# A change to a kernel

A Trainium2 kernel in raw Bass. Each change is traced through the code before it is run; then its result is given, and at the end why.

## The inputs

From the reference program:

~~~python
D_MODEL = 1024
BATCH = 1
SEQ = 512
DEPTH = 1
HEAD_DIM = 64
RWKV_WIDTH = D_MODEL // 2
RWKV_HEADS = RWKV_WIDTH // HEAD_DIM
DECAY_LORA = 64
ICLR_LORA = 64
RWKV_GN_EPS = 64e-5
NSA_WIDTH = D_MODEL // 4
NSA_HEADS = NSA_WIDTH // HEAD_DIM
N_BRANCH = 3
CMP_BLOCK = 32
CMP_STRIDE = 16
SEL_BLOCK = 64
SEL_TOPK = 16
WINDOW = 512
MEM_LEN = 256
MEM_WIDTH = D_MODEL // 4
MEM_HEADS = 4
MEM_HEAD_DIM = MEM_WIDTH // MEM_HEADS
MIX_WIDTH = RWKV_WIDTH + NSA_WIDTH + MEM_WIDTH
ROPE_THETA = 500000.0
ROPE_DIM = HEAD_DIM // 4
Q_BLOCK = 128
NORM_EPS = 1e-6
NEG_INF = -1e30
FORCE_SCORE = 1e4
RWKV_SIZES = (RWKV_WIDTH, RWKV_WIDTH, RWKV_WIDTH, RWKV_WIDTH, DECAY_LORA, ICLR_LORA)
NSA_SIZES = (NSA_WIDTH, NSA_WIDTH, NSA_HEADS * N_BRANCH) + (HEAD_DIM,) * 6
MEM_SIZES = (MEM_WIDTH, MEM_WIDTH)
RWKV_COLS = sum(RWKV_SIZES)
NSA_COLS = sum(NSA_SIZES)
MEM_COLS = sum(MEM_SIZES)
IN_COLS = RWKV_COLS + NSA_COLS + MEM_COLS
DEPTH_2 = 2
CHUNK = 64
QBLOCK = 128
EPS = 1e-6
SB_DH = 64
def setup_inputs(seed=0):
    out = dict(first_inputs(seed))
    for name, value in second_inputs(seed + 1).items():
        if name != "x":
            out[name + "_2"] = value
    return out
def setup_inputs(seed=0):
    import zlib
    import numpy as np
    out = dict(_drawn_inputs(seed))
    spreads = {}
    factors = {'rwkv_w_up': 8.0,
     'rwkv_k_k': 3.803,
     'rwkv_ln_w': 3.191,
     'rwkv_ln_b': 6.769,
     'nsa_gate_b': 4.463,
     'nsa_out_g': 2.962,
     'mem_out_g': 2.835,
     'ev_norm_2': 3.02,
     'diff_lq1_2': 8.0,
     'diff_subln_2': 5.265,
     'mla_g_cq_2': 8.0,
     'mla_g_ckv_2': 8.0,
     'od_norm_2': 6.231,
     'xa_norm_2': 8.0,
     'xa_mem_norm_2': 8.0,
     'final_norm_2': 2.845}
    for name, (base, spread) in spreads.items():
        noise = np.random.default_rng([zlib.crc32(name.encode()), seed]).standard_normal(out[name].shape)
        drawn = base * np.exp(spread * noise) if base else spread * noise
        out[name] = jnp.asarray(drawn.astype(out[name].dtype))
    for name, factor in factors.items():
        out[name] = (out[name] * factor).astype(out[name].dtype)
    return out
~~~

## The kernel

This version passes the check below. Parts that the changes do not touch are left out, as marked.

~~~python
from contextlib import ExitStack
from itertools import zip_longest
import concourse.bass as bass
from concourse import mybir
F32 = mybir.dt.float32
F32R = mybir.dt.float32r
ALU = mybir.AluOpType
ACT = mybir.ActivationFunctionType
AX = mybir.AxisListType.X
P = 128
T = 512
ND = 8
# ... lines 13 to 22 left out
CCOLS = [("ident", 128), ("ones", 128), ("blk", 128), ("ntri", 128), ("nones", 128), ("causal", 128),
# ... lines 24 to 31 left out
COFF, CN = offsets(CCOLS)
class Counts:
    def __init__(self, sems, banks):
        self.sems, self.banks = sems, banks
        self.at, self.release = {}, {}
# ... lines 37 to 44 left out
    def tell(self, eng, *key, frees=None):
        self.n[eng] += 1
        self.at[eng, key] = self.n[eng]
        if frees is not None:
            self.release[frees] = (eng, key)
        return self.sems[eng], 1
    def also(self, eng, *key):
        self.at[eng, key] = self.n[eng]
    def done(self, eng, *key):
        return self.sems[eng], 0 if self.counting else self.at[eng, key]
    def own(self, eng):
        return self.sems[eng], self.n[eng]
# ... lines 57 to 74 left out
    def bank(self, *key):
        return self.banks[self.where[key]]
    def unit(self, name, u):
# ... lines 78 to 105 left out
    return ap.unsqueeze(1).to_broadcast([128, n, ap.shape[1]])
def mm(pe, out, lhsT, rhs, start, stop):
# ... lines 108 to 114 stand in the diff
        a.wait_ge(*K.done("pe", "unit", u - 3))
    a.activation(M.wr[u % 3][:, 0:1024], M.raw[u % 4], ACT.Copy).then_inc(*K.tell("act", "hi", u))
# ... lines 117 to 129 left out
def dense(K, M, pe, key, name, unit, hi, lo, nk=8, m=(0, 128), n=T, wk=0, fresh=None, same=None, last=True):
# ... lines 131 to 143 left out
        done = mm(pe, out, w_lo, hi[k], False, k == nk - 1)
# ... lines 145 to 148 left out
def split_hi(K, M, a, name, i, src, hi, gcol, width=T):
    a.activation(hi, src, ACT.Copy, scale=gcol).then_inc(*K.tell("act", *name, "hi", i))
# ... lines 151 to 154 left out
def square(K, a, name, i, src, acc, tmp, scale=1.0):
# ... lines 156 to 163 left out
def stats_tensor(K, M, pe, name, acc, n=T, last=7, ones="ones"):
# ... lines 165 to 174 left out
    K.table = "log"
def rsqrt(K, a, name, dst, src, scale, bias, frees):
    log_table(K, a)
    a.activation(dst, src, ACT.Ln, bias=bias, scale=scale).then_inc(*K.tell("act", *name, "ln", frees=frees))
    a.wait_ge(*K.own("act"))
    a.activation(dst, dst, ACT.Exp, scale=-0.5).then_inc(*K.tell("act", *name, "R"))
def stats_scalar(K, M, a, name, R, d, n=T):
    a.wait_ge(*K.done("pe", *name, "ss"))
    rsqrt(K, a, name, R, K.bank(*name, "ss")[:, 0:n], 1.0 / d, M.PV("eps6"), (*name, "ss"))
def tanh(K, a, out, in_, scale=1.0, bias=0.0):
    K.table = "exp"
    return a.activation(out, in_, ACT.Tanh, scale=scale, bias=bias)
def evac(K, M, v, key, dst, R, m=128, scale=None):
    v.wait_ge(*K.done("pe", *key))
    v.wait_ge(*K.own("dve"))
    if scale is not None:
        v.scalar_tensor_tensor(out=dst, in0=K.bank(*key)[0:m, 0:dst.shape[1]], scalar=scale, in1=R, op0=ALU.mult,
                               op1=ALU.mult).then_inc(*K.tell("dve", *key, frees=key))
        return
    v.tensor_tensor(dst, K.bank(*key)[0:m, 0:dst.shape[1]], R, ALU.mult).then_inc(
        *K.tell("dve", *key, frees=key))
def turn_tensor(K, M, pe, key, src, m=128):
# ... lines 197 to 200 left out
        done = tr(pe, M, b[:, j * m:j * m + m], src[0:m, j * 128:j * 128 + 128])
    done.then_inc(*K.tell("pe", *key, "t"))
def turn_scalar(K, a, key, dst, m=128):
    a.wait_ge(*K.done("pe", *key, "t"))
    a.activation(dst, K.bank(*key, "t")[:, 0:4 * m], ACT.Copy).then_inc(
        *K.tell("act", *key, "t", frees=(*key, "t")))
class Item:
# ... lines 208 to 216 stand in the diff
        if len(self.heads) * nk <= T:
            return tiles[n % 2][0][:, hh * nk:hh * nk + nk]
        return tiles[n % 2][hh][:, 0:nk]
    def banks(self, n):
        return [self.heads] if len(self.heads) * self.items[n].nk <= T else [[hh] for hh in self.heads]
def head_tensor(K, M, pe, h):
    end = len(h.items)
    for step in range(end + 2):
# ... lines 225 to 239 left out
        if n >= 0:
# ... lines 241 to 248 left out
            cs = slice(item.i * 128, item.i * 128 + 128)
            for j in range(item.nk // 128):
                for hh in h.heads:
                    pt = h.place(h.pt, n, hh)
# ... lines 253 to 258 left out
        if 0 <= n < end:
            nk = h.items[n].nk
            pe.wait_ge(*K.done("dve", *h.key, "pr", n))
            for g, group in enumerate(h.banks(n)):
                b = K.take(*h.key, "t", n, g)
                pe.wait_ge(*K.clear(*h.key, "t", n, g))
                for z, hh in enumerate(group):
                    pr = h.place(h.pr, n, hh)
                    for j in range(0, nk, 128):
# ... lines 268 to 273 stand in the diff
        n = step - 1
        if 0 <= n < end:
            item, st = h.items[n], h.st[n % 2]
# ... lines 277 to 283 left out
            for hh in h.heads:
                pr = h.place(h.pr, n, hh)
                v.tensor_scalar(pr, pr, st[:, 6 + hh:7 + hh], None, ALU.mult).then_inc(
                    *K.tell("dve", *h.key, "pr", n))
        n = step
        if n < end:
# ... lines 290 to 306 stand in the diff
    for step in range(end + 2):
        n = step
        if n < end:
            nk, st = h.items[n].nk, h.st[n % 2]
            a.wait_ge(*K.done("dve", *h.key, "nmax", n))
            if n >= 2:
# ... lines 313 to 319 stand in the diff
            nk = h.items[n].nk
            if n >= 2:
                a.wait_ge(*K.done("pe", *h.key, "pv", n - 2))
            for g, group in enumerate(h.banks(n)):
                a.wait_ge(*K.done("pe", *h.key, "t", n, g))
                dst = h.pt[n % 2][0][:, 0:len(group) * nk] if len(group) > 1 else h.place(h.pt, n, group[0])
                a.activation(dst, K.bank(*h.key, "t", n, g)[:, 0:len(group) * nk], ACT.Copy).then_inc(
                    *K.tell("act", *h.key, "pt", n, frees=(*h.key, "t", n, g)))
        yield
def silu_scalar(K, a, key, src, tmp):
    a.wait_ge(*K.done("dve", *key))
    tanh(K, a, tmp, src, scale=0.5).then_inc(*K.tell("act", *key, "th"))
# ... lines 332 to 352 left out
def memory_split_scalar(K, M, a, name, mem, gname, hi, acc, tmp, which=range(ND)):
# ... lines 354 to 357 left out
def memory_split_vector(K, M, v, name, mem, gname, hi, lo, acc, tmp, which=range(ND)):
# ... lines 359 to 361 left out
def memory_tensor(K, M, pe, name, wname, n, hi, lo, acc, tmp):
    first = True
    for a in range(0, n, 2):
        for u in (a, a + 1):
# ... lines 366 to 368 left out
            first = False
# ... lines 370 to 393 left out
def memory_scalar(K, M, a, name, n, vap, R):
    first = True
    for a0 in range(0, n, 2):
        for u in (a0, a0 + 1):
# ... lines 398 to 400 left out
            first = False
            yield
        for u in (a0, a0 + 1):
# ... lines 404 to 406 left out
            a.wait_ge(*K.done("pe", *name, "vt", u))
            a.activation(vap(0, u), b[:, 0:128], ACT.Copy).then_inc(*K.tell("act", *name, "vt0", u))
            a.activation(vap(1, u), b[:, 128:256], ACT.Copy).then_inc(
                *K.tell("act", *name, "vt", u, frees=(*name, "vt", u)))
# ... lines 411 to 416 stand in the diff
def start_vector(K, M, v):
    g = M.first
    v.wait_ge(*K.landed("cst", 2))
# ... lines 420 to 427 left out
    v.tensor_scalar(M.omm, M.PV("mu", 0, 17), -1.0, 1.0, ALU.mult, ALU.add).then_inc(*K.tell("dve", "omm"))
# ... lines 429 to 432 left out
def start_scalar(K, M, a):
    g = M.first
    a.wait_ge(*K.landed("cst", 2))
    for i in range(ND):
        a.wait_ge(*K.landed(f"x{i}", 1))
        split_hi(K, M, a, N0, i, M.X[i], M.hi[0][i], M.PV("norm_in_g", i))
        if i == 1:
# ... lines 440 to 445 stand in the diff
    yield
    yield from memory_tensor(K, M, pe, M0, "w_mem_kv", 2, g.mem_hi, g.mem_lo, g.mem_acc, g.mem_vtmp)
def first_memory_vector(K, M, v):
    g = M.first
# ... lines 450 to 487 left out
def half(x):
    return slice(x * 64, x * 64 + 64)
def masks_vector(K, M, v):
    v.wait_ge(*K.landed("rm", 3))
    for tile in M.lm2:
        masks = r3(tile, 4)
# ... lines 494 to 500 stand in the diff
        for h in range(2):
# ... lines 502 to 517 left out
        done = mm(pe, K.bank(*k, "ti", h)[half(q), c * 64:c * 64 + 64], L.KR(c, 0)[half(h), half(q)],
                  L.a[half(h), at:at + 64], c == 0, True)
# ... lines 520 to 555 left out
        done = mm(pe, K.bank(*k, "th", h)[half(h), at:at + 64], L.Xt[half(h), at:at + 64],
                  L.Z[half(h), q * 256 + c * 64:q * 256 + c * 64 + 64], c == 0 and q == 0, True)
# ... lines 558 to 572 left out
        done = tr(pe, M, b[:, c * 128:c * 128 + 128], L.TH[:, c * 128:c * 128 + 128])
# ... lines 574 to 696 left out
        cs = slice(c * 128, c * 128 + 128)
# ... lines 698 to 749 left out
    k, sh, st = ("rw", i), M.first, L.st
# ... lines 751 to 772 left out
        cs = slice(c * 128, c * 128 + 128)
# ... lines 774 to 801 left out
    for half, base in enumerate((L.kr0, L.kr1)):
# ... lines 803 to 854 left out
def rwkv_scalar(K, M, a, i, L):
    k, st = ("rw", i), L.st
# ... lines 857 to 862 left out
    for name, x, bias in (("w", L.sg, M.w0h), ("a", L.a, M.a0h)):
# ... lines 864 to 870 left out
    a.activation(L.Sx, L.Sx, ACT.Exp, scale=-DECAY_C).then_inc(*K.tell("act", *k, "Ex"))
    a.activation(L.sg, L.S, ACT.Exp, scale=DECAY_C).then_inc(*K.tell("act", *k, "E2"))
    a.wait_ge(*K.own("act"))
    a.activation(L.S, L.S, ACT.Exp, scale=-DECAY_C).then_inc(*K.tell("act", *k, "E"))
# ... lines 875 to 878 left out
    a.activation(L.tmp, L.tmp, ACT.Exp, scale=-0.5).then_inc(*K.tell("act", *k, "kn"))
# ... lines 880 to 884 left out
    for name, dst, scale in (("vt", L.vt, 1.0), ("kt", L.kt, 1.0), ("bt", L.bt, -1.0)):
# ... lines 886 to 890 left out
    for c in range(4):
        cs = slice(c * 128, c * 128 + 128)
# ... lines 893 to 916 left out
def rope_vector(K, v, key, src, dst, cos, sin, tmp, made=None):
# ... lines 918 to 926 left out
def nsa_tensor(K, M, pe):
# ... lines 928 to 942 left out
    before = None
    for key, u, src in (("q0", 17, s.q[0]), ("q1", 18, s.q[1]), ("ks", 24, s.ks), ("kw", 25, s.kw), ("vsw", 26, s.tmp2)):
# ... lines 945 to 952 left out
        before = (key,), "rot_n", src, K.done("dve", key)
# ... lines 954 to 963 left out
    for h in range(4):
        hp = slice((h % 2) * 64, (h % 2) * 64 + 64)
# ... lines 966 to 973 left out
def nsa_vector(K, M, v):
    s, R = M.nsa, M.first.R
# ... lines 976 to 979 left out
    for half in range(2):
# ... lines 981 to 992 left out
    before = None
    for key, src, dst in (("q0", s.q[0], s.qr[0]), ("q1", s.q[1], s.qr[1]), ("ks", s.ks, s.ks), ("kw", s.kw, s.kw),
# ... lines 995 to 1004 left out
        before = (key,), src, dst
        weight_lo(K, M, v)
# ... lines 1007 to 1012 stand in the diff
    v.wait_ge(*K.done("act", "gl", "t"))
    for tt in range(4):
        v.tensor_tensor(gl3[:, tt, :], gl3[:, tt, :], M.PV("gate_b", 0, 12), ALU.add).then_inc(
            *K.tell("dve", "gl", "bias"))
# ... lines 1017 to 1021 left out
    v.wait_ge(*K.landed("cmask", 1))
    v.wait_ge(*K.done("pe", "cs"))
    for h in range(4):
        v.tensor_tensor(cp3[:, h * 4:h * 4 + 4, :], bv[h % 2][:, h * 4:h * 4 + 4, :], cma, ALU.add).then_inc(
# ... lines 1026 to 1053 left out
def nsa_scalar(K, M, a):
# ... lines 1055 to 1060 left out
    for key in ("q0", "q1", "ks", "kw", "vsw"):
# ... lines 1062 to 1072 left out
    a.wait_ge(*K.done("dve", "cs", "sub"))
    a.activation(cp3, cp3, ACT.Exp, scale=0.125).then_inc(*K.tell("act", "cs", "e"))
    yield
    yield
def nsa_heads(M, z):
# ... lines 1078 to 1081 left out
    items = []
    for br, k in enumerate((s.ks, s.kw)):
        for i in range(4):
            items.append(Item(i, i * 128 + 128,
                              [[(s.qr[z][hp, i * 128:i * 128 + 128], k[hp, 0:i * 128 + 128])] for hp in rows],
# ... lines 1087 to 1093 stand in the diff
    K.take("nsao", z, bank=6)
    pe.wait_ge(*K.done("dve", "cp"))
    for hh in range(2):
# ... lines 1097 to 1105 left out
    for hh in range(2):
# ... lines 1107 to 1130 left out
    for hh in range(2):
# ... lines 1132 to 1145 left out
def mem_heads(M, z):
    s = M.memh
    rows = [slice(0, 64), slice(64, 128)]
# ... lines 1149 to 1155 stand in the diff
    yield
    K.take("memo", z, bank=7)
# ... lines 1158 to 1161 left out
    block_norm_tensor(K, M, pe, ("memy", z), s.pr[1][0])
    yield
    yield
# ... lines 1165 to 1171 stand in the diff
    v.tensor_copy(y, K.bank("memo", z)).then_inc(*K.tell("dve", "memo", z, frees=("memo", z)))
    weight_lo(K, M, v)
    evac(K, M, v, ("mgt", z), s.q, M.first.R)
# ... lines 1175 to 1196 left out
def first_layer(rwkv, nsa, heads, memory, mem, then=()):
# ... lines 1198 to 1210 left out
class Next:
    def __init__(self, name, gname, hi, lo):
        self.name, self.gname, self.hi, self.lo = name, gname, hi, lo
def residual_tensor(K, M, pe, key, wname, u0, hi, lo, fresh=None):
    for u in range(ND):
        dense(K, M, pe, (*key, u), wname, u0 + u, hi, lo, fresh=fresh if u == 0 else None)
def residual_vector(K, M, v, key, nxt=None, squares=None):
# ... lines 1218 to 1226 left out
def residual_scalar(K, M, a, key, nxt=None, squares=None):
# ... lines 1228 to 1266 left out
def factors_scalar(K, M, a):
# ... lines 1268 to 1270 left out
    a.activation(g.t, g.t, ACT.Ln, bias=M.PV("eps6"), scale=1.0 / 1024).then_inc(*K.tell("act", *EV, "ln"))
    a.wait_ge(*K.own("act"))
    a.activation(g.t, g.t, ACT.Exp, scale=-0.5).then_inc(*K.tell("act", *EV, "r"))
# ... lines 1274 to 1284 stand in the diff
        dense(K, M, pe, (*k, n), "ev_w_in", u, hi, lo)
# ... lines 1286 to 1289 left out
    for step in range(6):
        i = step
        if i < 4:
            nk = (i + 1) * 128
# ... lines 1294 to 1312 left out
        if 0 <= i < 4:
            b = K.take(*k, "t", i)
            pe.wait_ge(*K.clear(*k, "t", i))
            pe.wait_ge(*K.done("dve", *k, "pr", i))
# ... lines 1317 to 1323 left out
    mm(pe, b, M.C("ones"), L.sq, True, True).then_inc(*K.tell("pe", *k, "ss"))
    yield
# ... lines 1326 to 1335 stand in the diff
        i = step - 1
        if 0 <= i < 4:
            nk, st, pr = (i + 1) * 128, L.st[i % 2], L.pr[i % 2]
# ... lines 1339 to 1342 left out
            v.tensor_scalar(pr[:, 0:nk], pr[:, 0:nk], st[:, 4:5], None, ALU.mult).then_inc(
                *K.tell("dve", *k, "p1", i))
            v.wait_ge(*K.own("dve"))
            v.scalar_tensor_tensor(out=pr[:, 0:nk], in0=L.pr2[:, 0:nk], scalar=st[:, 5:6], in1=pr[:, 0:nk],
                                   op0=ALU.mult, op1=ALU.add).then_inc(*K.tell("dve", *k, "pr", i))
        i = step
        if i < 4:
# ... lines 1350 to 1364 stand in the diff
        yield
    yield
    v.wait_ge(*K.done("act", *k, "ss", "R"))
    v.scalar_tensor_tensor(out=M.Y[h], in0=M.Y[h], scalar=M.ls[:, 5:6], in1=L.sq, op0=ALU.mult,
                           op1=ALU.mult).then_inc(*K.tell("dve", "Y", 1, h))
    yield
def diff_scalar(K, M, a, h, L):
# ... lines 1372 to 1376 left out
    for step in range(6):
        i = step
        if i < 4:
            nk, st = (i + 1) * 128, L.st[i % 2]
            if i >= 1:
                a.wait_ge(*K.done("dve", *k, "pr", i - 1))
            a.wait_ge(*K.done("dve", *k, "nmax", i))
            if i >= 2:
# ... lines 1385 to 1391 stand in the diff
            nk = (i + 1) * 128
# ... lines 1393 to 1395 left out
            a.activation(L.pt[i % 2][:, 0:nk], K.bank(*k, "t", i)[:, 0:nk], ACT.Copy).then_inc(
                *K.tell("act", *k, "pt", i, frees=(*k, "t", i)))
        if step == 5:
            a.wait_ge(*K.done("dve", *k, "o"))
            a.activation(L.sq, M.Y[h], ACT.Square).then_inc(*K.tell("act", *k, "sq"))
# ... lines 1401 to 1407 left out
    stats_tensor(K, M, pe, name, M.acc, last=n - 1)
def mla_tensor(K, M, pe):
# ... lines 1410 to 1418 left out
    stats_tensor(K, M, pe, MQ, M.acc, last=1)
# ... lines 1420 to 1422 left out
    stats_tensor(K, M, pe, MK, M.acc, last=0)
# ... lines 1424 to 1426 left out
    unit = None
    for m in range(6):
        if m == 0:
            pe.wait_ge(*K.done("dve", *MQ, "lo", 1))
        unit = dense(K, M, pe, ("uq", m), "uq", m // 4, q_hi, q_lo, nk=2, wk=m % 4 * 2,
# ... lines 1432 to 1436 left out
    unit = None
    for h in range(4):
        if h == 0:
            pe.wait_ge(*K.done("dve", *MK, "lo", 0))
        unit = dense(K, M, pe, ("ukn", h), "ukv", 0, k_hi, k_lo, nk=1, wk=h, same=unit, last=False)
# ... lines 1442 to 1444 left out
        pe.wait_ge(*K.clear("ukv", h, "t"))
        pe.wait_ge(*K.done("act", "ukv", h))
        for j in range(4):
            done = tr(pe, M, b[:, j * 128:j * 128 + 128], s.pr[h % 2][:, j * 128:j * 128 + 128])
        done.then_inc(*K.tell("pe", "ukv", h, "t"))
        yield
def low_vector(K, M, v, name, n, gname, c, hi, lo):
    v.wait_ge(*K.done("act", *name, "R"))
    for i in range(n):
        v.scalar_tensor_tensor(out=c[i], in0=c[i], scalar=M.PV(gname, i), in1=M.even.R, op0=ALU.mult,
                               op1=ALU.mult).then_inc(*K.tell("dve", *name, "c", i))
    for i in range(n):
        v.wait_ge(*K.done("act", *name, "hi", i))
# ... lines 1458 to 1463 stand in the diff
    rope_vector(K, v, ("kr",), s.kr, s.kr, s.cos, s.sin, s.pr[0])
    yield
    for n, u in enumerate((12, 13)):
        project(K, M, v, ("low", u), s.kn[n])
# ... lines 1468 to 1494 left out
def mla_scalar(K, M, a):
# ... lines 1496 to 1513 left out
    for m in range(6):
# ... lines 1515 to 1517 left out
        dst = M.Y[4 + m] if m < 4 else s.qrp[m - 4]
# ... lines 1519 to 1522 left out
    for h in range(4):
# ... lines 1524 to 1528 left out
        a.activation(s.kn[h], K.bank("ukn", h), ACT.Copy).then_inc(*K.tell("act", "ukn", h, frees=("ukn", h)))
        a.wait_ge(*K.done("pe", "ukv", h))
        a.activation(s.pr[h % 2], K.bank("ukv", h), ACT.Copy).then_inc(*K.tell("act", "ukv", h, frees=("ukv", h)))
        yield
        a.wait_ge(*K.done("pe", "ukv", h, "t"))
        a.activation(s.vn[h], K.bank("ukv", h, "t"), ACT.Copy).then_inc(
            *K.tell("act", "ukv", h, "t", frees=("ukv", h, "t")))
        yield
def mla_head(M, h, L):
    s = M.even
    hp = slice((h % 2) * 64, (h % 2) * 64 + 64)
    v3 = r3(s.vn[h], 4)
    items = [Item(i, i * 128 + 128,
                  [[(M.Y[4 + h][:, i * 128:i * 128 + 128], s.kn[h][:, 0:i * 128 + 128]),
# ... lines 1543 to 1549 stand in the diff
def mla_head_vector(K, M, v, h, L):
    yield from head_vector(K, M, v, mla_head(M, h, L))
def mla_head_scalar(K, M, a, h, L):
    for n, _ in enumerate(head_scalar(K, M, a, mla_head(M, h, L))):
        if n == 5:
            a.wait_ge(*K.done("pe", "ml", h, "pv", 3))
            a.activation(M.Y[4 + h], K.bank("mlo", h), ACT.Copy).then_inc(*K.tell("act", "Y", 1, 4 + h, frees=("mlo", h)))
        yield
def even_layer(M, mla, head, diff):
    A, B, C = M.even.lanes
# ... lines 1560 to 1563 left out
        yield
def cross_head(M, n, h, L):
# ... lines 1566 to 1572 stand in the diff
        dense(K, M, pe, ("xq", n, h, z), f"wq{n}", 2 * h + z, M.hi[r], M.lo[r], fresh=fresh if z == 0 else None)
        if fresh is not None and z == 0:
            stats_tensor(K, M, pe, fresh, M.acc)
def queries_vector(K, M, v, n, h, fresh=None):
    for z in range(2):
# ... lines 1578 to 1584 stand in the diff
        if fresh is not None and z == 0:
            stats_scalar(K, M, a, fresh, M.R, 1024)
# ... lines 1587 to 1632 left out
def cross_layer(M, keys, head):
    A, B = M.cross.lanes
# ... lines 1635 to 1644 left out
def mlp_vector(K, M, v, n, r, nxt, squares=None):
# ... lines 1646 to 1660 left out
def mlp_scalar(K, M, a, n, r, nxt, squares=None):
# ... lines 1662 to 1680 left out
def sb_tensor(K, M, pe, z, L, r):
# ... lines 1682 to 1692 left out
    for j in (3, 2, 1, 0):
        q0, n = j * 128, T - j * 128
        for hh in range(2):
            hp = slice(hh * 64, hh * 64 + 64)
            b = K.take(*k, "s", j, hh)
# ... lines 1698 to 1704 stand in the diff
    pe.wait_ge(*K.clear(*k, "o"))
    pe.wait_ge(*K.done("act", *k, "v", "t"))
    pe.wait_ge(*K.done("act", *k, "aw", 0, 1))
    for j in range(4):
        for hh in range(2):
# ... lines 1710 to 1713 left out
def sb_sums_tensor(K, M, pe, z, L):
# ... lines 1715 to 1717 left out
    for j in (3, 2, 1, 0):
        n = T - j * 128
# ... lines 1720 to 1726 stand in the diff
                mm(pe, b[:, at:n], M.nones, sb_parts(L.hi, hh, i), False, False)
                mm(pe, b[:, at:n], M.nones, sb_parts(L.lo, hh, i), False, False)
            mm(pe, b[:, 0:n], M.ntri, sb_parts(L.hi, hh, j), False, False)
            mm(pe, b[:, 0:n], M.ntri, sb_parts(L.lo, hh, j), False, True).then_inc(*K.tell("pe", *k, "c", j, hh))
        yield
    yield
def sb_vector(K, M, v, z, L):
# ... lines 1734 to 1737 left out
    evac(K, M, v, (*k, "q"), L.q, M.R, scale=0.125)
    yield
    for n, dst in (("k", L.k), ("v", L.w[3])):
        weight_lo(K, M, v)
# ... lines 1742 to 1751 stand in the diff
def sb_softplus_vector(K, M, v, z, L):
# ... lines 1753 to 1755 left out
    for j in (3, 2, 1, 0):
        n = T - j * 128
        for hh in range(2):
            v.wait_ge(*K.done("act", *k, "ln", j, hh))
            v.scalar_tensor_tensor(out=sb_parts(L.hi, hh, j), in0=K.bank(*k, "s", j, hh)[:, 0:n], scalar=0.0,
                                   in1=sb_parts(L.w, hh, j), op0=ALU.max, op1=ALU.add).then_inc(
                *K.tell("dve", *k, "hi", j, hh))
        for hh in range(2):
# ... lines 1764 to 1767 left out
        for hh in range(2):
            v.wait_ge(*K.done("dve", *k, "rest", j, hh))
            v.tensor_tensor(sb_parts(L.lo, hh, j), sb_parts(L.rest, hh, j), sb_parts(L.w, hh, j),
                            ALU.add).then_inc(*K.tell("dve", *k, "lo", j, hh))
# ... lines 1772 to 1774 left out
def sb_scalar(K, M, a, z, L):
    k = ("sb", z)
# ... lines 1777 to 1783 stand in the diff
    weight_hi(K, M, a)
    yield
    turn_scalar(K, a, (*k, "v"), L.v)
    for j in (3, 2, 1, 0):
# ... lines 1788 to 1794 stand in the diff
            log_table(K, a)
            a.wait_ge(*K.own("act"))
            a.activation(sp, sp, ACT.Ln, bias=M.PV("one")).then_inc(*K.tell("act", *k, "ln", j, hh))
# ... lines 1798 to 1807 left out
        for hh in range(2):
# ... lines 1809 to 1815 left out
def sb_layer(M, main, behind):
    A, B, C = M.sb.lanes
# ... lines 1818 to 1896 left out
def load(K, s, name, dst, src):
    s.dma_start(dst, src).then_inc(*K.sent(name))
def sync_program(K, M, s, dram):
    load(K, s, "cst", M.pv, dram["pvec"])
    for n, (name, u) in enumerate(K.units):
# ... lines 1902 to 1924 left out
        if (name, u) == ("w_out", 2):
            s.wait_ge(*K.done("pe", "rw", 1, "var"))
            for i in range(ND):
                load(K, s, f"x{i}", M.X[i], dram["xT"][i])
        if (name, u) == ("w_out", 5):
            s.wait_ge(*K.done("dve", "r0", 0))
# ... lines 1931 to 1937 stand in the diff
            s.wait_ge(*K.done("dve", "r1" if name == "ev_w_out" else "r4", 0))
            for i in range(ND):
                load(K, s, f"mem{i}", M.cross.mem[i], dram["mem2T"][i])
# ... lines 1941 to 1947 left out
def build(nc, dram):
    with ExitStack() as ctx:
        def sb(name, cols, dt=F32):
            return ctx.enter_context(nc.sbuf_tensor(name, [P, cols], dt))[:, :]
        M = Memory()
        cst_at = fence_address(nc.sbuf_base)
        M.cst, M.pv, omm, st = sb("cst", CN), sb("pv", PN), sb("omm", 40), [sb(f"st{i}", 66) for i in range(16)]
        M.raw = [sb(f"raw{i}", 1024) for i in range(4)]
        M.wr = [sb(f"wr{i}", 2048, F32R) for i in range(3)]
        at = fence_address(nc.sbuf_base)
        sb("tiles", (TILES + 32) * T + 16)
        def tile(name, n, dt=F32):
            return nc.alloc_sbuf_tensor_at(name, [P, T], dt, offset=at + n * T * 4)[:, :]
# ... lines 1961 to 1966 left out
        M.C = lambda name: M.cst[:, COFF[name][0]:COFF[name][0] + COFF[name][1]]
        M.PV = lambda name, i=0, n=1: M.pv[:, POFF[name][0] + i:POFF[name][0] + i + n]
        M.omm, M.w0h, M.a0h, M.ls = omm[:, 0:17], omm[:, 17:21], omm[:, 21:25], omm[:, 25:31]
        M.two = omm[:, 31:39]
        M.X, M.Y = tiles("X", 0, 8), tiles("Y", 8, 8)
        M.hi = [[tile(f"hi{r}_{i}", plain(r, i), F32R) for i in range(ND)] for r in range(2)]
        M.lo = [[tile(f"lo{r}_{i}", plain(r, 8 + i), F32R) for i in range(ND)] for r in range(2)]
        M.mem_hi, M.mem_lo = [halves(x[0:4]) for x in M.hi], [halves(x[0:4]) for x in M.lo]
        M.R, M.acc, M.sq = tile("R", 16), tile("acc", 17), tiles("sq", 18, 2)
        M.by_dve = [(0, i) for i in range(8)] + [(1, i) for i in range(4)]
        g = M.first = Memory()
        g.R, g.m512, M.lm2, g.lora, g.wdad = M.R, tile("m512", 17), tiles("lm", 18, 2), tile("lora", 20), tile("wdad", 21)
        g.lm = lambda l: M.lm2[l // 4][:, l % 4 * 128:l % 4 * 128 + 64]
        g.eye = M.lm2[0][:, 64:128]
# ... lines 1981 to 1990 left out
        def pair_tiles(name, n, g_at, xf, s4, y, stats, after=None):
# ... lines 1992 to 2005 left out
        A = [pair_tiles(f"ra{i}_", [*range(22, 32), 33, 35], 32, 33, range(0, 8), i, st[0]) for i in range(2)]
        late = ("rw", 3, "pg")
        B = pair_tiles("rb_", [plain(1, 8 + i) for i in range(8)] + [36, 37, 42, 38], 39, 20,
                       [plain(0, i) for i in range(8)], 2, st[1], late)
        C = pair_tiles("rc_", [plain(1, i) for i in range(8)] + [40, 41, 43, 44], 45, 42,
                       [plain(0, 8 + i) for i in range(8)], 3, st[12], late)
        M.rwkv, M.before = [*A, B, C], [None, 0, None, None]
# ... lines 2013 to 2018 stand in the diff
        s.tmp, s.tmp2 = tile("nsa_tmp", plain(1, 14)), tile("nsa_tmp2", plain(1, 15))
        s.kexp = nc.alloc_sbuf_tensor_at("nsa_kexp", [P, 2 * T], F32, offset=at + plain(1, 2) * T * 4)[:, :]
        s.sq, s.pr = s.tmp2, [tiles("nsa_pra", 38, 2), tiles("nsa_prb", 40, 2)]
        s.pt = [tiles("nsa_pta", 42, 2), [tile("nsa_ptb0", plain(1, 0)), tile("nsa_ptb1", plain(1, 1))]]
        s.h, s.kc, s.vc, s.gl, s.sc, s.st = st[2:4], st[4], st[5], st[6], st[7], st[8:10]
        s = M.memh = Memory()
        s.q, s.st = tile("mem_q", plain(1, 9)), st[10:12]
        s.pr, s.pt = [[x] for x in tiles("mem_pr", plain(1, 10), 2)], [[x] for x in tiles("mem_pt", plain(1, 12), 2)]
        s = M.between = Memory()
        s.R, s.t, s.acc, s.sq = tile("r", 31), tile("rt", 30), tile("facc", 32), tiles("fsq", 33, 2)
# ... lines 2029 to 2035 stand in the diff
        A, B, C = s.lanes = Memory(), Memory(), Memory()
        A.pr, A.pt, A.st, A.bank = s.pr, [s.cos, s.sin], st[0:2], 5
        for L, name, at_, bank in ((B, "db_", list(range(39, 46)) + [plain(0, 3)], 6),
                                   (C, "dc_", [plain(0, i) for i in (4, 5, 6, 7, 11, 12, 13, 14)], 7)):
            L.q, L.k, L.v, L.pr2 = (tile(name + n, at_[i]) for i, n in enumerate(("q", "k", "v", "p2")))
            L.pr, L.pt = [[tile(f"{name}{n}{i}", at_[j + i]) for i in range(2)] for n, j in (("pr", 4), ("pt", 6))]
# ... lines 2042 to 2044 left out
        s.mem, s.acc, s.sq = halves(tiles("mem", 20, 4)), tile("macc", 32)[:, 0:256], [t[:, 0:256] for t in tiles("msq", 33, 2)]
        kt, vt = tiles("kt", 24, 4), tiles("vt", 28, 4)
        s.kap = lambda u: kt[u // 2][:, u % 2 * 256:u % 2 * 256 + 256]
        s.vap = lambda mt, u: vt[mt * 2 + u // 4][:, u % 4 * 128:u % 4 * 128 + 128]
        s.vtmp, s.R = tiles("mv", 35, 2), tile("mR", 37)[:, 0:256]
        s.lanes = Memory(), Memory()
        for i, L in enumerate(s.lanes):
            L.pr, L.pt = tiles(f"x{i}_pr", 38 + 4 * i, 2), tiles(f"x{i}_pt", 40 + 4 * i, 2)
            L.st, L.banks = st[2 * i:2 * i + 2], (4 + 2 * i, 5 + 2 * i)
        M.mlp_tmp = tiles("mlp", 20, 4)
        s = M.sb = Memory()
        s.lanes = Memory(), Memory(), Memory()
        for L, name, at_ in zip(s.lanes, ("sa_", "sb_", "sc_"), (
                [*range(20, 32), 44, 45, 18, 19], [*range(32, 44), *(plain(0, i) for i in range(12, 16))],
                [*(plain(0, i) for i in range(12)), 17, 13, 14, 15])):
            L.q, L.k, L.v, L.w = tile(name + "q", at_[0]), tile(name + "k", at_[1]), tile(name + "v", at_[2]), [
                tile(f"{name}w{i}", at_[3 + i]) for i in range(5)]
# ... lines 2062 to 2069 stand in the diff
        for counting in (True, False):
            K.begin(counting)
# ... lines 2072 to 2078 left out
def _constants():
# ... lines 2080 to 2096 left out
    def tables(half, base):
        inv = f(base) ** (-np.arange(half, dtype=f) / f(half))
        ang = np.arange(T, dtype=f)[None, :] * inv.astype(f)[:, None]
        cos, sin = np.ones((128, T), f), np.zeros((128, T), f)
# ... lines 2101 to 2107 left out
    strict, incl = (a < b).astype(f), (a <= b).astype(f)
# ... lines 2109 to 2130 left out
def _layout(x):
# ... lines 2132 to 2162 left out
    ukv = x["mla_w_ukv_2"][0].reshape(128, 4, 2, 128).transpose(0, 2, 1, 3)
# ... lines 2164 to 2193 left out
def kernel(**inputs):
# ... lines 2195 to 2199 left out
    dram = {}
    for name, a in arrays.items():
        dram[name] = nc.dram_tensor("d_" + name, a.shape, mybir.dt.from_np(a.dtype), kind="ExternalInput").ap()
    dram["outT"] = nc.dram_tensor("d_outT", (8, 128, T), F32, kind="ExternalOutput").ap()
# ... lines 2204 to 2207 left out
~~~

## The check

Each version is built for the chip and then run in the instruction-level simulator with its race detector on. The run must end, and the outputs must be finite and agree with the reference within bounds. A version can fail by a data race, a semaphore race, a deadlock, NaN or inf, wrong values, a read of memory that it has not written, or a refusal by the build. The simulator fills memory that was never written with NaN and refuses most reads of bytes that still belong to an earlier tile.

## Change 1, to the kernel above

~~~diff
--- before.py
+++ after.py
@@ -108,7 +108,7 @@
     return pe.matmul(out, lhsT, rhs, start=start, stop=stop, skip_group_check=True)
 def tr(pe, M, out, in_):
     n = in_.shape[0]
-    return pe.transpose(out, in_, M.C("ident")[0:n, 0:n])
+    return pe.transpose(out, in_, M.unit.bitcast(F32)[0:n, 0:n])
 def round_unit(K, M, a, u):
     a.wait_ge(*K.landed(f"raw{u % 4}", u // 4 + 1))
     if u >= 3:
@@ -208,9 +208,9 @@
     def __init__(self, i, nk, prods, outs, gate=None):
         self.i, self.nk, self.prods, self.outs, self.gate = i, nk, prods, outs, gate
 class Heads:
-    def __init__(self, key, items, scale, ready, values, pr, pt, st, diag=None, first=True):
+    def __init__(self, key, items, scale, ready, values, pr, pt, st, mask=None, first=True):
         self.key, self.items, self.scale, self.ready, self.values = key, items, scale, ready, values
-        self.pr, self.pt, self.st, self.diag, self.first = pr, pt, st, diag, first
+        self.pr, self.pt, self.st, self.mask, self.first = pr, pt, st, mask, first
         self.heads = range(len(items[0].prods))
     def place(self, tiles, n, hh):
         nk = self.items[n].nk
@@ -268,6 +268,9 @@
                         done = tr(pe, M, b[:, z * nk + j:z * nk + j + 128], pr[:, j:j + 128])
                 done.then_inc(*K.tell("pe", *h.key, "t", n, g))
         yield
+def masked_max(K, v, b, mask, scale, nmax, *key):
+    v.tensor_tensor_reduce(out=b, in0=b, in1=mask, scale=-scale, scalar=3e38, op0=ALU.add, op1=ALU.min,
+                           accum_out=nmax).then_inc(*K.tell("dve", *key))
 def head_vector(K, M, v, h):
     w, end = len(h.heads), len(h.items)
     for step in range(end + 2):
@@ -290,17 +293,11 @@
             nk, st = h.items[n].nk, h.st[n % 2]
             v.wait_ge(*K.done("pe", *h.key, "s", n))
             for hh in h.heads:
-                b = K.bank(*h.key, "s", n, hh)
-                if h.diag is not None:
-                    v.tensor_tensor(b[:, nk - 128:nk], b[:, nk - 128:nk], h.diag, ALU.add).then_inc(
-                        *K.tell("dve", *h.key, "diag", n, hh))
-            v.wait_ge(*K.own("dve"))
-            for hh in h.heads:
-                v.tensor_reduce(st[:, hh:hh + 1], K.bank(*h.key, "s", n, hh)[:, 0:nk], AX, ALU.max).then_inc(
-                    *K.tell("dve", *h.key, "max", n, hh))
-            v.wait_ge(*K.own("dve"))
-            v.tensor_scalar(st[:, 2:2 + w], st[:, 0:w], -h.scale, None, ALU.mult).then_inc(
-                *K.tell("dve", *h.key, "nmax", n))
+                b, nmax = K.bank(*h.key, "s", n, hh)[:, 0:nk], st[:, 2 + hh:3 + hh]
+                if h.mask is not None:
+                    masked_max(K, v, b, h.mask[:, T - nk:T], h.scale, nmax, *h.key, "nmax", n)
+                else:
+                    v.tensor_reduce(nmax, b, AX, ALU.max, negate=True).then_inc(*K.tell("dve", *h.key, "nmax", n))
         yield
 def head_scalar(K, M, a, h):
     end = len(h.items)
@@ -313,7 +310,7 @@
                 a.wait_ge(*K.done("pe", *h.key, "t", n - 2, len(h.banks(n - 2)) - 1))
             for hh in h.heads:
                 a.activation(h.place(h.pr, n, hh), K.bank(*h.key, "s", n, hh)[:, 0:nk], ACT.Exp,
-                             bias=st[:, 2 + hh:3 + hh], scale=h.scale, accum_out=st[:, 4 + hh:5 + hh]).then_inc(
+                             bias=st[:, 2 + hh:3 + hh], scale=1.0 if h.mask is None else -1.0, accum_out=st[:, 4 + hh:5 + hh]).then_inc(
                     *K.tell("act", *h.key, "e", n, hh, frees=(*h.key, "s", n, hh)))
         n = step - 1
         if 0 <= n < end:
@@ -411,6 +408,7 @@
 N0, M0 = ("n", 0), ("m", 0)
 def start_tensor(K, M, pe):
     pe.wait_ge(*K.landed("cst", 2))
+    pe.wait_ge(*K.done("act", "unit"))
     b = K.take("lam")
     pe.wait_ge(*K.done("dve", "lqk"))
     mm(pe, b[:, 0:2], M.C("ones")[0:64, :], M.ls[0:64, 0:2], True, True).then_inc(*K.tell("pe", "lam"))
@@ -440,6 +438,7 @@
             round_unit(K, M, a, 0)
         square(K, a, N0, i, M.X[i], g.x_acc, g.x_tmp)
     round_unit(K, M, a, 1)
+    a.activation(M.unit, M.C("ident"), ACT.Copy).then_inc(*K.tell("act", "unit"))
 def first_memory_tensor(K, M, pe):
     g = M.first
     yield
@@ -494,7 +493,7 @@
         v.tensor_copy(masks[64:128, :, 0:64], masks[64:128, :, 64:128]).then_inc(*K.tell("dve", "masks"))
     v.wait_ge(*K.own("dve"))
     for q in range(2):
-        v.tensor_copy(M.first.eye[half(q), :], M.C("ident")[half(q), half(q)]).then_inc(*K.tell("dve", "eye"))
+        v.tensor_copy(M.first.eye[half(q), :], M.unit.bitcast(F32)[half(q), half(q)]).then_inc(*K.tell("dve", "eye"))
 QUARTERS = [(c, h, q) for c in range(4) for h in range(2) for q in range(2)]
 def inverse_tensor(K, M, pe, k, L):
     for c in range(4):
@@ -1007,6 +1006,8 @@
         evac(K, M, v, (key,), src, R)
         yield
     weight_lo(K, M, v)
+    v.memset(s.mask[:, 0:384], 0.0).then_inc(*K.tell("dve", "mask0"))
+    v.tensor_copy(s.mask[:, 384:T], M.C("causal")).then_inc(*K.tell("dve", "mask"))
     evac(K, M, v, ("gl",), s.tmp[0:12, :], R[0:12, :], 12)
     yield
     gl3 = s.gl[:, 0:48].rearrange("p (t c) -> p t c", t=4)
@@ -1087,7 +1088,7 @@
                               [[(("nsao", z), hp.start, lambda j, br=br: vs3[:, j, br * 64:br * 64 + 64])]
                                for hp in rows], gl5[:, i, 2 * z:2 * z + 2, 1 + br]))
     return Heads(("nsa", z), items, 0.125, [("dve", "kw", "rope")], [("act", "vsw", "t")], s.pr, s.pt, s.st,
-                 diag=M.C("causal"), first=False)
+                 mask=s.mask, first=False)
 def nsa_heads_tensor(K, M, pe, z):
     s = M.nsa
     cp3 = s.cp.rearrange("p (g c) -> p g c", g=16)[:, :, 0:31]
@@ -1149,7 +1150,7 @@
     items = [Item(i, 256, [[(s.q[hp, i * 128:i * 128 + 128], M.first.kap(z)[hp, :])] for hp in rows],
                   [[(("memo", z), hp.start, lambda j, hp=hp: M.first.vap(j, z)[:, hp])] for hp in rows])
              for i in range(4)]
-    return Heads(("memh", z), items, 0.125, [("dve", "mq", z)], [("act", *M0, "vt", 1)], s.pr, s.pt, s.st)
+    return Heads(("memh", z), items, 1.0, [("dve", "mq", z)], [("act", *M0, "vt", 1)], s.pr, s.pt, s.st)
 def mem_heads_tensor(K, M, pe, z):
     s = M.memh
     dense(K, M, pe, ("mq", z), "w_in", 21 + z, M.hi[0], M.lo[0])
@@ -1165,7 +1166,7 @@
 def mem_heads_vector(K, M, v, z):
     s, y = M.memh, M.Y[6 + z]
     weight_lo(K, M, v)
-    evac(K, M, v, ("mq", z), s.q, M.first.R)
+    evac(K, M, v, ("mq", z), s.q, M.first.R, scale=0.125)
     yield
     yield from head_vector(K, M, v, mem_heads(M, z))
     v.wait_ge(*K.done("pe", "memo", z))
@@ -1274,11 +1275,11 @@
 def scale_vector(K, M, v, name, gname, i, R):
     v.scalar_tensor_tensor(out=M.X[i], in0=M.X[i], scalar=M.PV(gname, i), in1=R, op0=ALU.mult,
                            op1=ALU.mult).then_inc(*K.tell("dve", *name, "x", i))
-def project(K, M, v, key, dst):
+def project(K, M, v, key, dst, scale=None):
     weight_lo(K, M, v)
     if key == ("kr",):
         factors_vector(K, M, v)
-    evac(K, M, v, key, dst, M.R)
+    evac(K, M, v, key, dst, M.R, scale=scale)
 def diff_tensor(K, M, pe, h, L):
     k, hi, lo = ("df", h), M.hi[1], M.lo[1]
     for n, u in (("q", h), ("k", 4 + h), ("v", 8 + h)):
@@ -1326,10 +1327,10 @@
     yield
 def diff_vector(K, M, v, h, L):
     k = ("df", h)
-    for n, dst in (("q", L.q), ("k", L.k), ("v", L.sq)):
-        project(K, M, v, (*k, n), dst)
-        yield
     slope = 2.0 ** (-8.0 * (h + 1) / 4)
+    for n, dst, scale in (("q", L.q, 0.125 / slope), ("k", L.k, None), ("v", L.sq, None)):
+        project(K, M, v, (*k, n), dst, scale)
+        yield
     if h < 2:
         v.wait_ge(*K.landed("cs", 4))
     for step in range(6):
@@ -1350,15 +1351,7 @@
             nk, st = (i + 1) * 128, L.st[i % 2]
             v.wait_ge(*K.done("pe", *k, "s", i, 1))
             for z in range(2):
-                b = K.bank(*k, "s", i, z)
-                v.scalar_tensor_tensor(out=b[:, 0:nk], in0=M.even.dist(i), scalar=slope * 8.0, in1=b[:, 0:nk],
-                                       op0=ALU.mult, op1=ALU.add).then_inc(*K.tell("dve", *k, "bias", i, z))
-            v.wait_ge(*K.own("dve"))
-            for z in range(2):
-                v.tensor_reduce(st[:, z:z + 1], K.bank(*k, "s", i, z)[:, 0:nk], AX, ALU.max).then_inc(
-                    *K.tell("dve", *k, "max", i, z))
-            v.wait_ge(*K.own("dve"))
-            v.tensor_scalar(st[:, 6:8], st[:, 0:2], -0.125, None, ALU.mult).then_inc(*K.tell("dve", *k, "nmax", i))
+                masked_max(K, v, K.bank(*k, "s", i, z)[:, 0:nk], M.even.dist(i), slope, st[:, 6 + z:7 + z], *k, "nmax", i)
         if step == 5:
             v.wait_ge(*K.done("pe", *k, "pv", 3))
             v.tensor_copy(M.Y[h], K.bank(*k, "o")).then_inc(*K.tell("dve", *k, "o", frees=(*k, "o")))
@@ -1385,7 +1378,7 @@
                 a.wait_ge(*K.done("pe", *k, "t", i - 2))
             for z, pr in enumerate((L.pr[i % 2], L.pr2)):
                 a.activation(pr[:, 0:nk], K.bank(*k, "s", i, z)[:, 0:nk], ACT.Exp, bias=st[:, 6 + z:7 + z],
-                             scale=0.125, accum_out=st[:, 2 + z:3 + z]).then_inc(
+                             scale=-1.0, accum_out=st[:, 2 + z:3 + z]).then_inc(
                     *K.tell("act", *k, "e", i, z, frees=(*k, "s", i, z)))
         i = step - 1
         if 0 <= i < 4:
@@ -1458,6 +1451,7 @@
         v.tensor_tensor(lo[i], c[i], hi[i].bitcast(F32), ALU.subtract).then_inc(*K.tell("dve", *name, "lo", i))
 def mla_vector(K, M, v):
     s = M.even
+    v.memset(s.cm[:, 0:384], 0.0).then_inc(*K.tell("dve", "cm0"))
     project(K, M, v, ("kr",), s.kr)
     yield
     v.wait_ge(*K.landed("mcs", 2))
@@ -1543,7 +1537,7 @@
                     (s.qrp[h // 2][hp, i * 128:i * 128 + 128], s.kr[hp, 0:i * 128 + 128])]],
                   [[(("mlo", h), 0, lambda j: v3[:, j, :])]]) for i in range(4)]
     return Heads(("ml", h), items, 192.0 ** -0.5, [("act", "ukn", h), ("dve", "qrp", h // 2, "rope")],
-                 [("act", "ukv", h, "t")], [[x] for x in L.pr], [[x] for x in L.pt], L.st, diag=s.cm)
+                 [("act", "ukv", h, "t")], [[x] for x in L.pr], [[x] for x in L.pt], L.st, mask=s.cm)
 def mla_head_tensor(K, M, pe, h, L):
     K.take("mlo", h, bank=L.bank)
     yield from head_tensor(K, M, pe, mla_head(M, h, L))
@@ -1566,7 +1560,7 @@
     s = M.cross
     items = [Item(i, 256, [[(M.Y[2 * h + z][:, i * 128:i * 128 + 128], s.kap(2 * h + z)) for z in range(2)]],
                   [[(("xo", n, h, z), 0, lambda j, z=z: s.vap(j, 2 * h + z)) for z in range(2)]]) for i in range(4)]
-    return Heads(("xh", n, h), items, 1.0 / 16, [("dve", "xq", n, h, 1), ("dve", "m", n + 1, "k", 2 * h + 1)],
+    return Heads(("xh", n, h), items, 1.0, [("dve", "xq", n, h, 1), ("dve", "m", n + 1, "k", 2 * h + 1)],
                  [("act", "m", n + 1, "vt", 2 * h + 1)], [[x] for x in L.pr], [[x] for x in L.pt], L.st)
 def queries_tensor(K, M, pe, n, h, r, fresh=None):
     for z in range(2):
@@ -1578,7 +1572,7 @@
         weight_lo(K, M, v)
         if fresh is not None and z == 0:
             v.wait_ge(*K.done("act", *fresh, "R"))
-        evac(K, M, v, ("xq", n, h, z), M.Y[2 * h + z], M.R)
+        evac(K, M, v, ("xq", n, h, z), M.Y[2 * h + z], M.R, scale=1.0 / 16)
 def queries_scalar(K, M, a, n, h, fresh=None):
     for z in range(2):
         weight_hi(K, M, a)
@@ -1698,7 +1692,11 @@
             pe.wait_ge(*K.clear(*k, "s", j, hh))
             if j == 3 and hh == 0:
                 pe.wait_ge(*K.done("dve", *k, "k"))
-            mm(pe, b[:, 0:n], L.k[hp, q0:q0 + 128], L.q[hp, q0:T], True, False).then_inc(*K.tell("pe", *k, "s", j, hh))
+            mm(pe, b[:, 0:n], L.k[hp, q0:q0 + 128], L.q[hp, q0:T], True, False)
+        pe.wait_ge(*K.done("act", "rounded"))
+        for hh in range(2):
+            mm(pe, K.bank(*k, "s", j, hh)[:, 0:128], M.unit, M.strict, False, False).then_inc(
+                *K.tell("pe", *k, "s", j, hh))
         yield
         yield
     b = K.take(*k, "o")
@@ -1720,7 +1718,6 @@
         yield
         for hh in range(2):
             b = K.bank(*k, "s", j, hh)
-            pe.wait_ge(*K.done("act", "tri"))
             pe.wait_ge(*K.done("dve", *k, "lo", j, hh))
             for i in range(3, j, -1):
                 at = (i - j) * 128
@@ -1742,10 +1739,6 @@
         evac(K, M, v, (*k, n), dst, M.R)
         yield
     for j in (3, 2, 1, 0):
-        for hh in range(2):
-            b = K.bank(*k, "s", j, hh)
-            v.wait_ge(*K.done("pe", *k, "s", j, hh))
-            v.tensor_tensor(b[:, 0:128], b[:, 0:128], M.C("sbm"), ALU.add).then_inc(*K.tell("dve", *k, "mask", j, hh))
         yield
         yield
     yield
@@ -1777,7 +1770,8 @@
     weight_hi(K, M, a)
     if z == 0:
         stats_scalar(K, M, a, OD, M.R, 1024)
-        a.activation(M.tri, M.cst[:, COFF["ntri"][0]:COFF["ntri"][0] + 256], ACT.Copy).then_inc(*K.tell("act", "tri"))
+        for name, rounded in (("ntri", M.ntri), ("nones", M.nones), ("sbm", M.strict)):
+            a.activation(rounded, M.C(name), ACT.Copy).then_inc(*K.tell("act", "rounded"))
     yield
     weight_hi(K, M, a)
     yield
@@ -1788,7 +1782,7 @@
         n = T - j * 128
         for hh in range(2):
             sp = sb_parts(L.w, hh, j)
-            a.wait_ge(*K.done("dve", *k, "mask", j, hh))
+            a.wait_ge(*K.done("pe", *k, "s", j, hh))
             a.activation(sp, K.bank(*k, "s", j, hh)[:, 0:n], ACT.Abs).then_inc(*K.tell("act", *k, "abs", j, hh))
             a.wait_ge(*K.own("act"))
             a.activation(sp, sp, ACT.Exp, scale=-1.0).then_inc(*K.tell("act", *k, "en", j, hh))
@@ -1931,7 +1925,7 @@
             for j in range(3):
                 w = min(T, 1280 - j * T)
                 load(K, s, "cs", M.even.dist_t[j][:, 0:w], dram["dist"][:, j * T:j * T + w])
-            load(K, s, "cs", M.even.cm, dram["cmask"])
+            load(K, s, "cs", M.even.cm[:, 384:T], dram["cmask"])
             load(K, s, "mcs", M.even.cos, dram["mla_cos"])
             load(K, s, "mcs", M.even.sin, dram["mla_sin"])
         if (name, u) in (("ev_w_out", 4), ("sb_w_out", 4)):
@@ -2013,6 +2007,7 @@
         s = M.nsa = Memory()
         s.cos, s.sin, s.w1, s.w2, s.cm = (tile("nsa_cos", 36), tile("nsa_sin", 37), tiles("cmp_w1", 38, 4),
                                           tile("cmp_w2", 42), tile("cmp_mask", 43))
+        s.mask = s.cos
         s.q, s.qr = tiles("nsa_q", plain(1, 0), 2), tiles("nsa_qr", plain(1, 2), 2)
         s.kcv, s.ks, s.kw, s.vsw, s.cp = (tile("nsa_" + n, plain(1, 4 + i)) for i, n in enumerate(
             ("kcv", "ks", "kw", "vsw", "cp")))
@@ -2029,7 +2024,7 @@
         s = M.even = Memory()
         d = s.dist_t = tiles("dist", 20, 3)
         s.dist = lambda i: (d[0][:, 0:128], d[2][:, 0:256], d[0][:, 128:512], d[1])[i]
-        s.cm = tile("cmask", 23)[:, 0:128]
+        s.cm = tile("cmask", 23)
         s.cos, s.sin, s.kr, s.kn, s.vn = (tile("mla_cos", 24), tile("mla_sin", 25), tile("mla_kr", 26),
                                           tiles("mla_kn", 27, 4), tiles("mla_vn", 31, 4))
         s.qrp, s.pr, s.R = tiles("mla_qr", 35, 2), tiles("mla_pr", 37, 2), s.kn[3]
@@ -2062,8 +2057,9 @@
             L.hi, L.lo = ([tile(f"{name}{half}{i}", at_[n], F32R) for i, n in enumerate(which)] for half, which in (
                 ("hi", (8, 9, 10, 0, 1)), ("lo", (11, 12, 13, 14, 15))))
             L.rest = [tile(f"{name}rest{i}", at_[11 + i]) for i in range(5)]
-        tri = nc.alloc_sbuf_tensor_at("tri", [P, 256], F32R, offset=cst_at + COFF["ntri"][0] * 4)[:, :]
-        M.tri, M.ntri, M.nones = tri, tri[:, 0:128], tri[:, 128:256]
+        M.unit, M.ntri, M.nones, M.strict = (
+            nc.alloc_sbuf_tensor_at("rounded_" + n, [P, 128], F32R, offset=cst_at + COFF[n][0] * 4)[:, :]
+            for n in ("ident", "ntri", "nones", "sbm"))
         banks = [ctx.enter_context(nc.psum_tensor(f"ps{i}", [P, 512], F32))[:, :] for i in range(8)]
         sems = {n: ctx.enter_context(nc.semaphore("s_" + n)) for n in ["pe", "dve", "act"] + LOADS}
         K = Counts(sems, banks)
~~~

### Trace

1. The hunks, nearly in the diff's order.
- `tr`: the identity becomes `M.unit.bitcast(F32)`.
- `Heads`: `diag` becomes `mask`.
- New `masked_max`: `tensor_tensor_reduce` in place on a PSUM bank, accumulator into `nmax`.
- `head_vector`: one instruction per head; two `K.own("dve")` waits go.
- `head_scalar`: Exp scale 1.0 or -1.0.
- `start_tensor` waits on ("act","unit"); `start_scalar` copies "ident" into `M.unit`.
- `masks_vector` reads `M.unit`.
- `nsa_vector` fills `s.mask`; `nsa_heads` passes it.
- `mem_heads`, `cross_head`: scale 1.0; their `evac` calls take 0.125 and 1/16.
- `project` takes `scale`; `diff_vector` scales q by 0.125/slope and uses `masked_max`; `diff_scalar` scale -1.0.
- `mla_vector` zeroes `s.cm[:, 0:384]`; `mla_head` passes `mask=s.cm`.
- `sb_tensor` adds a mask matmul; the "tri" wait and the DVE mask add go; `sb_scalar` rounds three constants and waits on PE.
- The cmask load goes to `cm[:, 384:T]`.
- `build`: `s.mask = s.cos` (tile 36), `s.cm` a full tile 23, four F32R aliases over `cst`.

2. Aliasing of `M.unit`. It sits at `cst_at + COFF["ident"][0] * 4`, 128 columns, 512 bytes per partition, the same bytes as `M.C("ident")`. The copy `a.activation(M.unit, M.C("ident"), ACT.Copy)` is in place. It follows `a.wait_ge(*K.landed("cst", 2))`, so the source is loaded. Values 0 and 1 are unchanged by rounding. Both printed readers now use the new name; any further reader of `M.C("ident")` would lie in omitted lines.

3. PE reading `M.unit`. `start_tensor` waits on ("act","unit") before its first matmul. Does this close a cycle? ACT before the copy waits on `x0`..`x7`, `raw0`, `raw1`; `round_unit` waits on PE only `if u >= 3`, and u is 0 and 1. The body of `square` is left out. The printed waits contain no PE term, so no cycle shows, and all transposes issue after that wait.

4. DVE reading `M.unit` in `masks_vector`. The printed waits are `K.landed("rm", 3)` and `K.own("dve")`; none names ("act","unit"). Order holds only if DVE earlier waited on a PE result, since PE passed the wait of step 3, or on a later ACT count. The `lam` matmul result and every `evac` of a matmul issued after PE's wait carry such a wait. The destination `g.eye` lies in tile 18 (`lm2[0]`), loaded under "rm". The call position of `masks_vector` is left out; such an `evac` before it closes the question, and the printed text cannot show which comes first. This stays a possible race.

5. Arithmetic of `masked_max`. Output is (s + mask)·(−scale); the accumulator is the minimum, seeded 3e38, which equals −scale·max(s+mask). ACT computes exp(−1·out + nmax) = exp(scale·(s+mask) − scale·max), the old value. Only one tensor input is in PSUM, as the Trainium skill, "PSUM — Partial Sum Buffer", requires of VectorE, and the write is fp32. Magnitude: a mask of −1e30 times −0.125 gives 1.25e29, below 3e38, and exp gives 0.

6. Mask slice `h.mask[:, T - nk:T]`. For nk=128: columns 384:512, the causal block. For nk=256: 256:512, 128 zeros then causal. For nk=512: 384 zeros then causal. This matches the old add on `b[:, nk-128:nk]`.

7. Removed waits in `head_vector`. With w=2, both heads tell ("nmax", n); `tell` overwrites `self.at`, so ACT waits on the count of hh=1, which needs both increments. The writes `st[:, 2+hh]` against ACT's bias read at n−2: trip n=2 uses `st[0]`. In step 1 of the loop the "n = step − 1" block handled item 0, which needs the Exp sums of item 0; its waits are left out, but the normalisation consumes `st[:, 4+hh]` written by that same Exp instruction. The wait on PE "s" for item n remains. The in-place PSUM write is followed by ACT only through "nmax". The unmasked branch gives −max of pre-scaled scores; 0.125 and 1/16 are powers of two, so the move into `evac` is exact.

8. `s.mask = s.cos`, tile 36. The memset and copy follow the rope loop and `weight_lo`. Do earlier DVE reads of `cos` finish first? The loop keeps `before = (key,), src, dst`, one key behind; keys are q0, q1, ks, kw and a fifth on tmp2 ("vsw"). The rope of kw runs in the fifth trip, ahead of `evac(K, M, v, (key,), src, R)`, whose `v.wait_ge(*K.own("dve"))` covers all earlier DVE instructions. The fifth key holds values and the only rope `nsa_heads` waits on is ("kw","rope"), so cos is likely finished. The following `evac` for "gl" repeats `K.own("dve")`, which orders the mask writes before the `masked_max` reads. Tile 36 also belongs to RWKV lane B; since `s.mask` reuses the same handle as `s.cos`, its lifetime now extends through the heads. Lane B carries `late = ("rw", 3, "pg")`, and `s.pr` in tiles 38 to 41 overlaps lanes B and C too; the schedule in `first_layer` is left out.

9. Differential heads. Old logits: 0.125·(qk + 8·slope·dist) = 0.125qk + slope·dist. New: q′ = q·0.125/slope, so slope·(q′k + dist) is the same. Slopes are 2^-2, 2^-4, 2^-6, 2^-8, giving factors 0.5, 2, 8, 32, exact. `st[:, 6+z]` is the bias column ACT reads. The wait `K.landed("cs", 4)` stays, with four "cs" loads.

10. `s.cm[:, 0:384]`, tile 23. The memset opens `mla_vector`. Other users of tile 23 include RWKV lane A (22..31) and `mlp_tmp` (20..23). The dist tiles 20 to 22 and the old cm are loaded after ("dve","r0",0) and stay live into the even layer, so the MLP cannot lie between that load and the even layer. RWKV use ended before the residual "r0", which DVE itself performs. The DMA writes 384:512, disjoint from the memset. `project` then runs `evac` with `K.own("dve")`, ordering the memset before the reads.

11. Stick-breaking matmul. For j=3: n=128; hh=0 and hh=1 take separate banks with start True; then `M.unit`ᵀ·`M.strict` adds to columns 0:128 with start False. The same skill page says a matmul without `first_mm` accumulates where the bit is set; the score matmul set columns 0:n on all four quadrants. Both operands are F32R. The score matmuls run on row tiles 0:64 and 64:128; the mask matmul spans all rows, writing the same bank as a row-tile matmul. The Trainium skill, "TensorE: Matmul & The Clock Gate", states matmuls start and end in program order, while the PSUM page warns that different row tiles of one tiling mode collide in one bank; here each bank sees only one 64-row tile and then a full-array matmul.

12. "rounded". Three tells; `done` yields the third, covering all. PE waits after issuing the j=3 scores; ACT issues the copies at z=0 after `stats_scalar`, which needs only the earlier "ss" matmul, so no cycle. The removed "tri" wait is covered, since `sb_sums_tensor` needs DVE "lo", downstream of PE "s". `M.C("sbm")` has lost its printed DVE reader. In `sb_softplus_vector`, DVE's read of the bank follows ACT "ln", after PE "s".

13. Weighing. No printed line gives a certain fault. The possible ones, by first met: a build refusal of `tensor_tensor_reduce`, `negate` or the mixed F32 and F32R group, on which the Trainium skill does not say; then the DVE read of `M.unit` in step 4. The riskiest new access that printed lines decide is the overwrite of tile 36, closed by `v.wait_ge(*K.own("dve"))` in `evac`. The forecast is a pass.

Verdict before the run: it passes the check (chance of passing: 62 in 100).

### Result

The version passed the check. It also gave the right result on a Trainium2 chip.

## Why change 1 passed

A near version read memory that it had not written, or went out of bounds:

~~~text
RuntimeError: Attempt to read data for sbuf tensor cst (id: 6) accessed memory that's potentially conflicting with
  - rounded_ident_420 (line 2059, 
~~~

From that version to this one:

~~~diff
--- before.py
+++ after.py
@@ -109,5 +109,5 @@
 def tr(pe, M, out, in_):
     n = in_.shape[0]
-    return pe.transpose(out, in_, M.C("ident")[0:n, 0:n])
+    return pe.transpose(out, in_, M.unit.bitcast(F32)[0:n, 0:n])
 def round_unit(K, M, a, u):
     a.wait_ge(*K.landed(f"raw{u % 4}", u // 4 + 1))
@@ -409,4 +409,5 @@
 def start_tensor(K, M, pe):
     pe.wait_ge(*K.landed("cst", 2))
+    pe.wait_ge(*K.done("act", "unit"))
     b = K.take("lam")
     pe.wait_ge(*K.done("dve", "lqk"))
@@ -438,4 +439,5 @@
         square(K, a, N0, i, M.X[i], g.x_acc, g.x_tmp)
     round_unit(K, M, a, 1)
+    a.activation(M.unit, M.C("ident"), ACT.Copy).then_inc(*K.tell("act", "unit"))
 def first_memory_tensor(K, M, pe):
     g = M.first
@@ -492,5 +494,5 @@
     v.wait_ge(*K.own("dve"))
     for q in range(2):
-        v.tensor_copy(M.first.eye[half(q), :], M.C("ident")[half(q), half(q)]).then_inc(*K.tell("dve", "eye"))
+        v.tensor_copy(M.first.eye[half(q), :], M.unit.bitcast(F32)[half(q), half(q)]).then_inc(*K.tell("dve", "eye"))
 QUARTERS = [(c, h, q) for c in range(4) for h in range(2) for q in range(2)]
 def inverse_tensor(K, M, pe, k, L):
@@ -1769,5 +1771,5 @@
     if z == 0:
         stats_scalar(K, M, a, OD, M.R, 1024)
-        for name, rounded in (("ident", M.unit), ("ntri", M.ntri), ("nones", M.nones), ("sbm", M.strict)):
+        for name, rounded in (("ntri", M.ntri), ("nones", M.nones), ("sbm", M.strict)):
             a.activation(rounded, M.C(name), ACT.Copy).then_inc(*K.tell("act", "rounded"))
     yield
~~~

The exposed place is the alias `M.unit`, an F32R tensor "rounded_ident" allocated at `cst_at + COFF[n][0] * 4`, on the 512 bytes per partition that `cst` holds for "ident". The rule comes from the check and the message: while bytes still belong to the new tensor that wrote them, the simulator refuses most reads of them under the other name.

The near version wrote `M.unit` in `sb_scalar`, in the "rounded" loop, while `tr` still read `M.C("ident")`. The message names that pair of tensors, `cst` against `rounded_ident_420`. It does not name the instruction; likely it is the first transpose after the copy, such as the one that `turn_scalar(K, a, (*k, "v"), L.v)` waits for.

This version hands the bytes over once, before any transpose. `start_scalar` ends with `a.activation(M.unit, M.C("ident"), ACT.Copy)`, which reads under the old name and writes under the new. `start_tensor` holds PE with `pe.wait_ge(*K.done("act", "unit"))`. Both `tr` and `masks_vector` read `M.unit.bitcast(F32)`, and "ident" is dropped from the "rounded" loop, where it would read `cst` after the handover.

The copy leaves 0 and 1 unchanged, so the near version's refusal is likely a matter of names only; no chip run of it is shown.

The trace in hindsight. One claim does not hold: step 13 says that printed lines decide the overwrite of tile 36, but the rope call whose place decides it lies in left-out lines. Steps 2 and 3 decided it: they found the alias over "ident", the move of both printed readers to `M.unit`, and PE's wait on ("act","unit"). Step 13 instead ranked tile 36 as the riskiest access, though the near version broke at the alias.

The run settles the doubts about the build accepting `tensor_tensor_reduce`, `negate` and the mixed F32 and F32R group, and the race detector raised nothing on the DVE read of step 4 or on tiles 36 and 23.

Steps 3, 4, 7, 8 and 10 rested on left-out lines, and step 5 assumed a mask value of −1e30 that the printed kernel lines do not show; in step 8 the fifth key and the place of the rope call were guessed.

To carry over. When a change adds a second tensor over the bytes of an existing one, find the first write under the new name and check that every later reader, shared helpers such as `tr` included, uses the new name while the bytes still belong to it, and is ordered after that write, by its own wait or by an earlier one.
